# A change to a kernel

A Trainium2 kernel in raw Bass. Each change is traced through the code before it is run; then its result is given, and at the end why.

## The inputs

From the reference program:

~~~python
D_MODEL = 1024
BATCH = 1
SEQ = 256
DEPTH = 2
CHUNK = 64
WINDOW = 128
WINDOW_CHUNKS = WINDOW // CHUNK
EPS = 1e-6
NEG_INF = -1e30
N_Q_HEADS = 8
N_KV_HEADS = 2
HEAD_DIM = 64
ATTN_WIDTH = N_Q_HEADS * HEAD_DIM
KV_WIDTH = N_KV_HEADS * HEAD_DIM
GLA_HEADS = 4
GLA_WIDTH = D_MODEL - ATTN_WIDTH
GLA_HEAD_V = GLA_WIDTH // GLA_HEADS
GLA_KEY_WIDTH = GLA_WIDTH // 2
GLA_HEAD_K = GLA_KEY_WIDTH // GLA_HEADS
GATE_RANK = 16
GATE_TAU = 16.0
D_FF = 2816
IN_COLS = ATTN_WIDTH + 2 * KV_WIDTH + 2 * GLA_KEY_WIDTH + GLA_WIDTH + GATE_RANK + GLA_WIDTH
kernel_name = "hymba_swa_sink_gla_macaron"
_drawn_inputs = setup_inputs
def setup_inputs(seed: int = 0) -> dict:
    key = jax.random.key(seed)
    ks = jax.random.split(key, 24)
    nrm = lambda k, shape, scale: jax.random.normal(k, shape, jnp.float32) * scale
    gain = lambda k, shape: 1.0 + 0.02 * jax.random.normal(k, shape, jnp.float32)
    L, D, F = DEPTH, D_MODEL, D_FF
    return {
        "x": jax.random.normal(ks[0], (BATCH, SEQ, D), jnp.float32),
        "ffn1_norm": gain(ks[1], (L, D)),
        "ffn1_w_gate": nrm(ks[2], (L, D, F), D ** -0.5),
        "ffn1_w_up": nrm(ks[3], (L, D, F), D ** -0.5),
        "ffn1_w_down": nrm(ks[4], (L, F, D), F ** -0.5),
        "mix_norm": gain(ks[5], (L, D)),
        "w_in": nrm(ks[6], (L, D, IN_COLS), D ** -0.5),
        "attn_sinks": nrm(ks[7], (L, N_Q_HEADS), 0.5),
        "attn_out_norm": gain(ks[8], (L, ATTN_WIDTH)),
        "gla_gate_up": nrm(ks[9], (L, GATE_RANK, GLA_KEY_WIDTH), GATE_RANK ** -0.5),
        "gla_gate_bias": nrm(ks[10], (L, GLA_KEY_WIDTH), 0.1),
        "gla_out_norm": gain(ks[11], (L, GLA_HEAD_V)),
        "w_out": nrm(ks[12], (L, D, D), D ** -0.5),
        "ffn2_norm": gain(ks[13], (L, D)),
        "ffn2_w_gate": nrm(ks[14], (L, D, F), D ** -0.5),
        "ffn2_w_up": nrm(ks[15], (L, D, F), D ** -0.5),
        "ffn2_w_down": nrm(ks[16], (L, F, D), F ** -0.5),
        "final_norm": gain(ks[17], (D,)),
    }
def setup_inputs(seed=0):
    import zlib
    import numpy as np
    out = dict(_drawn_inputs(seed))
    spreads = {}
    factors = {'ffn1_norm': 3.634,
     'attn_out_norm': 13.384,
     'gla_gate_bias': 2.728,
     'gla_out_norm': 20.429,
     'ffn2_norm': 6.114,
     'final_norm': 8.248,
     'attn_sinks': 4.845}
    for name, (base, spread) in spreads.items():
        noise = np.random.default_rng([zlib.crc32(name.encode()), seed]).standard_normal(out[name].shape)
        drawn = base * np.exp(spread * noise) if base else spread * noise
        out[name] = __import__('jax').numpy.asarray(drawn.astype(out[name].dtype))
    for name, factor in factors.items():
        out[name] = (out[name] * factor).astype(out[name].dtype)
    return out
~~~

## The kernel

This version passes the check below. Parts that the changes do not touch are left out, as marked.

~~~python
from contextlib import ExitStack
import concourse.bass as bass
from concourse import mybir
F32 = mybir.dt.float32
F32R = mybir.dt.float32r
I32 = mybir.dt.int32
ALU = mybir.AluOpType
ACT = mybir.ActivationFunctionType
AX = mybir.AxisListType
P = 128
SEQ = 256
D = 1024
DEPTH = 2
KT = D // P
TT = SEQ // P
FF = 2816
UC = 256
GROUPS = FF // UC
FT = UC // P
CHUNK = 64
NCH = SEQ // CHUNK
HEADS = 8
HD = 64
# ... lines 24 to 28 left out
SLOT = KT * UC
# ... lines 30 to 44 left out
LU = 2 * FU + MU
FFN_TURN = (0, (FU + MU) // 3)
MIX_TURN = FU // 3
TURNS = LU // 3
PIECES = KT // 2
WO_K = [(0,), (1,), (2, 3), (4,), (5,), (6, 7)]
WIDTH = [SLOT, KT * WIDE] + [SLOT] * 7 + [D * len(ks) for ks in WO_K]
(M_KV, M_V1, M_Q0, M_Q1, M_QG, M_KG, M_V0, M_R0, M_R1, M_WO) = range(10)
# ... lines 53 to 62 stand in the diff
    ctx = ExitStack()
    with ctx:
        def sb(name, shape, dt=F32):
            return ctx.enter_context(nc.sbuf_tensor(name, shape, dt))
        def sem(name):
            return ctx.enter_context(nc.semaphore(name))
        raw = sb("raw", [P, 3, KT * WIDE])
        whi = sb("whi", [P, 3, KT * WIDE], F32R)
# ... lines 71 to 77 stand in the diff
        sqsum = sb("sqsum", [P, SEQ])
        sqsum_a = sb("sqsum_a", [P, SEQ])
        par = sb("par", [P, NPAR])
        gain0 = sb("gain0", [P, KT])
        cst = sb("cst", [P, NCST])
# ... lines 83 to 89 stand in the diff
        work = sb("work", [P, 4 * FT, SEQ])
        a32, s32, u32, h32 = (work[:, FT * i:FT * (i + 1), :] for i in range(4))
        mx = sb("mx", [P, HEADS, 2])
        h_parts = sb("h_parts", [P, 4, FT, SEQ], F32R)
        hhi = [h_parts[:, i] for i in range(2)]
        hlo = [h_parts[:, 2 + i] for i in range(2)]
        kv = sb("kv", [P, 2, SEQ])
        qT = sb("qT", [P, 4, SEQ])
        lr_tok = sb("lr_tok", [P, TT, RANK])
        glr = sb("glr", [RANK, SEQ])
        va = sb("va", [P, TT, P])
        z = sb("z", [P, 2, SEQ])
# ... lines 102 to 129 left out
        ps = [ctx.enter_context(nc.psum_tensor(f"ps{i}", [P, 512], F32)) for i in range(8)]
        acc = [ps[4 + i][:, :].rearrange("p (m t) -> p m t", m=2) for i in range(4)]
        def tiles(bank):
            return ps[bank][:, :].rearrange("p (m t) -> p m t", m=2)
# ... lines 134 to 145 left out
        s_x = [sem(f"x_loaded{p}") for p in range(KT // 2)]
        s_piece = [[sem(f"piece{u}_{p}") if u else s_x[p] for p in range(PIECES)] for u in range(3)]
        hi_piece, lo_piece = sem("hi_piece"), sem("lo_piece")
# ... lines 149 to 154 left out
        hi_done = sem("hi_done")
        lo_done = sem("lo_done")
        unit_done = sem("unit_done")
        acc_pair = sem("acc_pair")
        resid_up = sem("resid_up")
        xhi_done = sem("xhi_done")
# ... lines 161 to 167 stand in the diff
        rb_ps = sem("rb_ps")
        rb_done = sem("rb_done")
        a_done, silu_done, u_done, h_done, hhi_done, hlo_done = (
            sem(n) for n in ("a_done", "silu_done", "u_done", "h_done", "hhi_done", "hlo_done"))
# ... lines 172 to 186 left out
        asq_done, asum_done, ass_done, rA_ps = (
            sem(n) for n in ("asq_done", "asum_done", "ass_done", "rA_ps"))
        osq_done, oss_done, rG_ps = (
# ... lines 190 to 196 stand in the diff
            def load(slot, turn, src, width, shape):
                sp.wait_ge(lo_done, 3 * turn + slot - 2)
                sp.sem_inc(waits_met, 1)
                dst = raw[:, slot, 0:width]
                if shape:
                    dst = dst.rearrange(*shape[0], **shape[1])
                sp.dma_start(dst, src).then_inc(loaded[slot], 16)
            by_k = (("p (k c) -> p k c",), dict(k=KT))
            by_f = (("p (k c) -> p k c",), dict(k=FT))
            def up_unit(w, l, g):
                return w[bass.ds(l, 1), :, bass.ds(g * UC, UC)].rearrange("a (k p) c -> p (a k) c", p=P)
            def down_unit(w, l, g):
                return w[bass.ds(l, 1), bass.ds(g * UC, UC), :].rearrange("a (k p) c -> p (a k) c", p=P)
            def group0(f, l, turn):
                load(0, turn, up_unit(fg[f], l, 0), SLOT, by_k)
                load(1, turn, up_unit(fu[f], l, 0), SLOT, by_k)
            def group(f, l, g, turn):
                load(2, turn + g - 1, up_unit(fg[f], l, g), SLOT, by_k)
                load(0, turn + g, up_unit(fu[f], l, g), SLOT, by_k)
                load(1, turn + g, down_unit(fd[f], l, g - 1), SLOT, by_f)
            for u, (w, c) in enumerate(((fg[0], 0), (fu[0], 0), (fg[0], UC))):
                pieces = w[0, :, c:c + UC].rearrange("(k p) c -> p k c", p=P)
                for p in range(PIECES):
                    two = slice(2 * p, 2 * p + 2)
                    if u == 0:
                        sp.dma_start(resid[:, two, :], xt[:, two, :]).then_inc(s_x[p], 16)
                    if u == 0 and p == 0:
                        sp.dma_start(gain0[:, :], gain0_d).then_inc(s_gain0, 16)
                    sp.dma_start(raw[:, u, 0:SLOT].rearrange("p (k c) -> p k c", k=KT)[:, two, :],
# ... lines 226 to 232 stand in the diff
                sp.wait_ge(xlo_done, KT * (3 * l + 1))
                sp.sem_inc(waits_met, 1)
                sp.dma_start(par[:, :], par_d[bass.ds(l, 1), :, :].rearrange("a p n -> p (a n)")).then_inc(s_par, 16)
                with sp.Fori(2, GROUPS) as g:
                    group(0, l, g, t0)
                load(2, t0 + GROUPS - 1, down_unit(fd[0], l, GROUPS - 1), SLOT, by_f)
                tm = t0 + MIX_TURN
                wi = w_in[bass.ds(l, 1), :, :].rearrange("a (k p) c -> p (a k) c", p=P)
                cols = {M_KV: C_K, M_V1: C_VG + UC, M_QG: C_QG, M_KG: C_KG, M_V0: C_VG,
                        M_R0: C_RG, M_R1: C_RG + UC}
                for i in range(MU):
# ... lines 244 to 246 left out
                    elif i in PAIRED:
# ... lines 248 to 256 left out
                        sp.wait_ge(lo_done, 3 * (tm + i // 3) + i % 3 - 2)
                        sp.sem_inc(waits_met, 1)
                        sp.dma_start(*halves[0]).then_inc(half_loaded[i % 3], 16)
                        sp.dma_start(*halves[1]).then_inc(loaded[i % 3], 16)
# ... lines 261 to 266 left out
                    load(i % 3, tm + i // 3, src, WIDTH[i], shape)
                t1 = t0 + FFN_TURN[1]
                group0(1, l, t1)
# ... lines 270 to 282 stand in the diff
        def _(pe):
            def three(o, w_hi, w_lo, x_hi, x_lo, start, stop):
                pe.matmul(o, w_hi, x_hi, start=start, stop=False, skip_group_check=True)
                pe.matmul(o, w_hi, x_lo, start=False, stop=False, skip_group_check=True)
                return pe.matmul(o, w_lo, x_hi, start=False, stop=stop, skip_group_check=True)
            def split_ready(slot, turn):
                pe.wait_ge(lo_done, 3 * turn + slot + 1)
            def weights(slot, k, per, a, n):
                return (whi[:, slot, k * per + a:k * per + a + n], wlo[:, slot, k * per + a:k * per + a + n])
            def up_tile(o, slot, ft):
                for k in range(KT):
                    w_hi, w_lo = weights(slot, k, UC, ft * P, P)
                    last = three(o, w_hi, w_lo, xhi[:, k, :], xlo[:, k, :], k == 0, k == KT - 1)
                return last
            def up(slot, turn, bank):
# ... lines 298 to 300 left out
                last.then_inc(unit_done, 1)
            def down(slot, turn, hb, first):
                split_ready(slot, turn)
                for ft in range(FT):
                    for m in range(KT):
                        w_hi, w_lo = weights(slot, ft, D, m * P, P)
                        last = three(acc[m // 2][:, m % 2, :], w_hi, w_lo, hhi[hb][:, ft, :], hlo[hb][:, ft, :],
                                     first and ft == 0 and m % 2 == 0, False)
                last.then_inc(unit_done, 1)
            def finish(slot, turn, per_k, x_hi, x_lo, pairs):
                split_ready(slot, turn)
                for m in range(KT):
                    for n, (h, lo) in enumerate(zip(x_hi, x_lo)):
                        w_hi, w_lo = weights(slot, n, per_k, m * P, P)
                        last = three(acc[m // 2][:, m % 2, :], w_hi, w_lo, h, lo, False, n == len(x_hi) - 1)
                    if m == KT - 1:
                        last.then_inc(unit_done, 1)
                    elif m % 2:
                        last.then_inc(acc_pair, 1)
            def square_sums(v):
                pe.wait_ge(sqsum_done, v + 1)
                for t in range(TT):
                    last = pe.matmul(ps[3][:, t:t + 1], sqsum[:, t * P:(t + 1) * P], ones[:, 0:1],
                                     start=True, stop=True, skip_group_check=True)
                last.then_inc(ss_done, 1)
            def spread(o, call, y, n):
                pe.wait_ge(rs_step, RS * (call + 1))
                for i in range(n):
                    last = pe.matmul(o[i // 4][:, i % 4 * P:(i % 4 + 1) * P], y[:, i:i + 1].to_broadcast([P, P]), ident,
                                     start=True, stop=True, skip_group_check=True)
                return last
            def spread_r(call, y):
                spread([ps[3][:, 256:512]], call, y, TT).then_inc(rb_ps, 1)
            def up_pairs(bank, slot, v):
                for p in range(KT // 2):
                    for ft in range(FT):
                        for k in (2 * p, 2 * p + 1):
                            if ft == 0:
                                pe.wait_ge(xlo_done, KT * v + k + 1)
                            w_hi, w_lo = weights(slot, k, UC, ft * P, P)
# ... lines 341 to 363 stand in the diff
                split_ready(1, t)
                pe.wait_ge(resid_up, 4 * (v + 1))
                up_tile(tiles(7)[:, 0, :], 1, 0)
                square_sums(v)
                up_tile(tiles(7)[:, 1, :], 1, 1).then_inc(unit_done, 1)
            def ffn(f, l):
                t = l * TURNS + FFN_TURN[f]
                v = 3 * l + 2 * f
# ... lines 372 to 379 stand in the diff
                    pe.wait_ge(resid_up, 4 * (3 * l + 3))
                else:
                    pe.wait_ge(resid_up, 4 * (3 * l + 1))
                down(1, t + 1, 0, True)
                with pe.Fori(2, GROUPS) as g:
# ... lines 385 to 393 left out
            def project(i, t, o, between=None):
# ... lines 395 to 400 left out
                last.then_inc(unit_done, 1)
            def project_tokens(i, t, outs, between=None):
# ... lines 403 to 405 left out
                for tt in range(TT):
                    for k in range(KT):
                        w_hi, w_lo = weights(slot, k, per, 0, per)
# ... lines 409 to 412 left out
                last.then_inc(unit_done, 1)
            def scores(s, l):
                j, b, bank = s // 2, HD * (s % 2), 5 + s % 3
                if s >= 3:
                    pe.wait_ge(S_ev, HEADS * l + s - 2)
# ... lines 418 to 423 left out
            def turn_probs(s, l):
                bank = 5 + s % 3
                pe.wait_ge(pn_done, HEADS * l + s + 1)
                if s < 3:
                    pe.wait_ge(S_ev, HEADS * (l + 1))
                else:
                    pe.wait_ge(pt_ev, HEADS * l + s - 2)
# ... lines 431 to 433 left out
            def mix(l):
# ... lines 435 to 494 left out
                for j in range(4):
                    bank = (7, 5)[j // 2]
                    pe.wait_ge(pt_ev, HEADS * l + max(2 * j + 2, (6, 7)[j // 2]))
# ... lines 498 to 510 left out
                pe.wait_ge(pt_ev, HEADS * ev)
# ... lines 512 to 539 left out
                spread([ps[3][:, 256:512]], 5 * l + 2, rs_y, TT).then_inc(rA_ps, 1)
# ... lines 541 to 562 left out
                for i in range(M_WO, MU - 1):
# ... lines 564 to 570 left out
                    for n, k in enumerate(ks):
                        for m in range(KT):
                            w_hi, w_lo = weights(slot, n, D, m * P, P)
                            last = three(acc[m // 2][:, m % 2, :], w_hi, w_lo, mixhi[k], mixlo[k],
                                         k == 0 and m % 2 == 0, False)
                    last.then_inc(unit_done, 1)
                    if i == M_WO + 1:
                        pe.wait_ge(o_ev, 2 * ev)
                        spread([ps[1], ps[2]], 5 * l + 3, rs_y, 8).then_inc(rG_ps, 1)
# ... lines 580 to 582 left out
            pe.sem_inc(unit_done, ST)
            pe.wait_ge(s_set, 1)
            for _ in range(WARM):
                pe.matmul(ps[3][:, 0:P], ones[:, :], ones[:, :], start=True, stop=True, skip_group_check=True)
# ... lines 587 to 604 stand in the diff
                                         start=m == 2 and t == 0, stop=m == KT - 1, skip_group_check=True)
            last.then_inc(ss_done, 1)
            spread_r(5 * DEPTH, rs_y)
        @block.scalar
        def _(act):
            def split_hi(slot, turn, width=SLOT, halves=False):
                act.wait_ge(loaded[slot], 16 * turn)
                act.wait_ge(unit_done, ST + 3 * turn + slot - 2)
                r, h, _ = split_views(slot, width, halves)
                nc.scalar.activation(h, r, ACT.Copy).then_inc(hi_done, 1)
            def first_hi(u, p):
                act.wait_ge(s_piece[u][p], 16 if u else 32)
                c = slice(2 * p * UC, (2 * p + 2) * UC)
                nc.scalar.activation(whi[:, u, c], raw[:, u, c], ACT.Copy
                                     ).then_inc(hi_piece if p < PIECES - 1 else hi_done, 1)
            def gains(v, gain):
                for p in range(KT // 2):
                    act.wait_ge(resid_up, 4 * v + p + 1)
                    for m in (2 * p, 2 * p + 1):
                        nc.scalar.activation(xhi[:, m, :], resid[:, m, :], ACT.Copy,
                                             scale=gain[:, m:m + 1]).then_inc(xhi_done, 1)
            def squares():
                for half in range(2):
                    four = slice(4 * half, 4 * half + 4)
                    nc.scalar.activation(sq[:, four, :], resid[:, four, :], ACT.Square).then_inc(sq_done, 1)
# ... lines 630 to 632 left out
            def h_hi(hb, n, turn=None):
                act.wait_ge(h_done, n + 1)
                if turn is not None:
                    act.wait_ge(unit_done, ST + 3 * turn + 2)
                nc.scalar.activation(hhi[hb][:, :, :], h32[:, :, :], ACT.Copy).then_inc(hhi_done, 1)
            def ffn(f, l, after):
# ... lines 639 to 641 left out
                nc.scalar.activation(unread[:, :], ones[:, 0:2], ACT.Silu).then_inc(table_in, 1)
# ... lines 643 to 657 left out
            def mix(l):
# ... lines 659 to 665 left out
                def v_out(i, outs):
                    act.wait_ge(unit_done, ST + 3 * t + i + 1)
# ... lines 668 to 674 left out
                act.wait_ge(rs_step, RS * (5 * l + 2))
                act.wait_ge(unit_done, ST + 3 * t + M_V1 + 1)
# ... lines 677 to 682 left out
                nc.scalar.copy(va[:, :, :].rearrange("p a b -> p (a b)"), ps[3][:, 0:2 * P]).then_inc(va_ev, 1)
# ... lines 684 to 711 left out
                def probs_out(s):
                    act.wait_ge(pt_ps, HEADS * l + s + 1)
                    nc.scalar.copy(PT[:, s, :], ps[5 + s % 3][:, 0:3 * P]).then_inc(pt_ev, 1)
# ... lines 715 to 727 stand in the diff
                    nc.scalar.copy(at32[:, 2 * b:2 * b + 2, :], tiles((7, 5)[b])).then_inc(at_ev, 1)
                    act.wait_ge(at_ev, 2 * l + b + 1)
                    nc.scalar.activation(sq[:, 2 * b:2 * b + 2, :], at32[:, 2 * b:2 * b + 2, :],
# ... lines 731 to 739 left out
                for b in range(2):
                    act.wait_ge(o_ps, 2 * l + b + 1)
                    nc.scalar.copy(o32[:, b:4:2, :], tiles(1 + b)).then_inc(o_ev, 1)
# ... lines 743 to 750 left out
                for b in range(2):
                    act.wait_ge(am_done, 4 * l + b + 3)
                    mixed_hi(xhi[:, 4 + 2 * b:6 + 2 * b, :], o32[:, 2 * b:2 * b + 2, :])
                split_mix(14)
            act.wait_ge(s_set, SETS)
            nc.scalar.activation(unread[:, :], ones[:, 0:2], ACT.Copy).then_inc(table_in, 1)
            act.wait_ge(s_gain0, 16)
            for p in range(PIECES):
                act.wait_ge(s_x[p], 32)
                for m in (2 * p, 2 * p + 1):
                    nc.scalar.activation(xhi[:, m, :], resid[:, m, :], ACT.Copy,
                                         scale=gain0[:, m:m + 1]).then_inc(xhi_done, 1)
                first_hi(0, p)
# ... lines 764 to 770 stand in the diff
                    split_hi(1, t0 + MIX_TURN, WIDTH[1])
                    act.wait_ge(s_par, 16 * (l + 1))
                    gains(3 * l + 1, par[:, G_MIX:G_MIX + KT])
                ffn(0, l, to_mixer)
                mix(l)
                t1 = t0 + FFN_TURN[1]
                split_hi(0, t1)
                split_hi(1, t1)
                gains(3 * l + 2, par[:, G_FFN2:G_FFN2 + KT])
# ... lines 780 to 786 stand in the diff
                        split_hi(2, t0 + TURNS)
                        squares()
                ffn(1, l, to_next)
            v = 3 * DEPTH
            for p in range(KT // 2):
                act.wait_ge(resid_up, 4 * v + p + 1)
                nc.scalar.activation(sq[:, 2 * p:2 * p + 2, :], resid[:, 2 * p:2 * p + 2, :],
                                     ACT.Square).then_inc(sq_done, 1)
            for m in range(KT):
                nc.scalar.activation(work[:, m, :], resid[:, m, :], ACT.Copy,
                                     scale=par[:, G_NEXT + m:G_NEXT + m + 1]).then_inc(scaled_done, 1)
        @block.vector
        def _(dve):
            def split_lo(slot, turn, width=SLOT, halves=False):
                dve.wait_ge(hi_done, 3 * turn + slot + 1)
                r, h, lo = split_views(slot, width, halves)
                nc.vector.tensor_tensor(lo, r, h.bitcast(F32), ALU.subtract).then_inc(lo_done, 1)
            def gain_lo(v, m, gain):
                dve.wait_ge(xhi_done, KT * v + m + 1)
                nc.vector.scalar_tensor_tensor(out=xlo[:, m, :], in0=resid[:, m, :], scalar=gain[:, m:m + 1],
                                               in1=xhi[:, m, :].bitcast(F32), op0=ALU.mult, op1=ALU.subtract
                                               ).then_inc(xlo_done, 1)
            def first_lo(u, p):
                if p < PIECES - 1:
                    dve.wait_ge(hi_piece, (PIECES - 1) * u + p + 1)
                else:
                    dve.wait_ge(hi_done, u + 1)
                c = slice(2 * p * UC, (2 * p + 2) * UC)
                nc.vector.tensor_tensor(wlo[:, u, c], raw[:, u, c], whi[:, u, c].bitcast(F32), ALU.subtract
                                        ).then_inc(lo_piece if p < PIECES - 1 else lo_done, 1)
            def residual(v, last_unit, scale, gain):
                for p in range(KT // 2):
                    if p < 3:
                        dve.wait_ge(acc_pair, 3 * (v - 1) + p + 1)
                    else:
                        dve.wait_ge(unit_done, ST + last_unit + 1)
                    x = resid[:, 2 * p:2 * p + 2, :]
                    nc.vector.scalar_tensor_tensor(out=x, in0=acc[p], scalar=scale, in1=x,
                                                   op0=ALU.mult, op1=ALU.add).then_inc(resid_up, 1)
                    if p and gain is not None:
                        gain_lo(v, 2 * p - 2, gain)
                        gain_lo(v, 2 * p - 1, gain)
                if gain is not None:
                    gain_lo(v, KT - 2, gain)
# ... lines 831 to 857 stand in the diff
                dve.wait_ge(sum_step, steps + 2)
                nc.vector.tensor_tensor(sqsum[:, :], sq[:, 0, :], sq[:, 1, :], ALU.add).then_inc(sqsum_done, 1)
            def norm_b(v):
                dve.wait_ge(rb_ps, v + 1)
                nc.vector.tensor_copy(rB[:, :], ps[3][:, 256:512]).then_inc(rb_done, 1)
            def r_tiles(n):
                return rB[:, :].unsqueeze(1).to_broadcast([P, n, SEQ])
            def gate_out(n, unit, bank=0):
                dve.wait_ge(unit_done, ST + unit + 1)
                nc.vector.tensor_tensor(a32[:, :, :], tiles(bank), r_tiles(2), ALU.mult).then_inc(a_done, 1)
            def up_out(n, unit, bank=1):
                dve.wait_ge(unit_done, ST + unit + 1)
                nc.vector.tensor_tensor(u32[:, :, :], tiles(bank), r_tiles(2), ALU.mult).then_inc(u_done, 1)
                dve.wait_ge(u_done, n + 1)
                dve.wait_ge(silu_done, n + 1)
                nc.vector.tensor_tensor(h32[:, :, :], s32[:, :, :], u32[:, :, :], ALU.mult).then_inc(h_done, 1)
# ... lines 874 to 901 left out
            def mix(l):
                t = l * TURNS + MIX_TURN
                v = 3 * l + 1
                ev = l + 1
                def split_mix(i):
# ... lines 907 to 913 stand in the diff
                norm_b(v)
                dve.wait_ge(rb_done, v + 1)
                done(M_KV)
                nc.vector.tensor_tensor(kv[:, :, :], tiles(0), r_tiles(2), ALU.mult).then_inc(kv_ev, 1)
                split_mix(4)
                dve.wait_ge(lr_ps, ev)
                nc.vector.tensor_copy(glr[:, :], ps[3][0:RANK, 0:SEQ]).then_inc(lr_ev, 1)
                def q_out(half, bank):
                    nc.vector.scalar_tensor_tensor(out=qT[:, 2 * half:2 * half + 2, :], in0=tiles(bank),
                                                   scalar=HD ** -0.5, in1=r_tiles(2), op0=ALU.mult, op1=ALU.mult
# ... lines 924 to 929 left out
                def biased(s):
                    dve.wait_ge(sc_ps, HEADS * l + s + 1)
# ... lines 932 to 941 left out
                for j in range(2):
                    nc.vector.tensor_tensor_scan(bb[:, j, :], keep[:, :], la[:, j, :], 0.0,
                                                 ALU.mult, ALU.add).then_inc(b_done, 1)
# ... lines 945 to 952 left out
                def maxima(half):
                    h = slice(4 * half, 4 * half + 4)
                    n = 2 * l + half
                    dve.wait_ge(S_ev, HEADS * l + 4 * half + 4)
# ... lines 957 to 962 left out
                    nc.vector.tensor_scalar(nm[:, h, :], mx[:, h, :], -1.0, None, ALU.mult).then_inc(nm_done, 1)
                    nc.vector.tensor_tensor(ds[:, h, :], sink[:, h, :], mx[:, h, :], ALU.subtract
                                            ).then_inc(ds_done, 1)
                def normalised(half):
                    h = slice(4 * half, 4 * half + 4)
                    n = 2 * l + half
                    dve.wait_ge(es_done, n + 1)
                    nc.vector.tensor_tensor(Lt[:, h, :], L[:, h, :], es[:, h, :], ALU.add).then_inc(inv_step, 1)
                    dve.wait_ge(inv_step, 2 * n + 1)
                    nc.vector.reciprocal(Li[:, h, :], Lt[:, h, :]).then_inc(inv_step, 1)
                    dve.wait_ge(inv_step, 2 * n + 2)
                    for s in range(4 * half, 4 * half + 4):
                        for tt, a, w in BLOCKS:
                            e = nc.vector.tensor_scalar(S[:, s, a:a + w], S[:, s, a:a + w], Li[:, s, tt:tt + 1],
                                                        None, ALU.mult)
                        e.then_inc(pn_done, 1)
                done(M_QG)
                nc.vector.scalar_tensor_tensor(out=qe[:, :, :], in0=tiles(1), scalar=DK ** -0.5, in1=r_tiles(2),
                                               op0=ALU.mult, op1=ALU.mult).then_inc(qg_ev, 1)
# ... lines 982 to 986 left out
                nc.vector.tensor_tensor(qe[:, :, :], qe[:, :, :], eb[:, :, :], ALU.mult).then_inc(qe_done, 1)
                split_mix(7)
                done(M_KG)
                nc.vector.tensor_tensor(kg[:, :, :], tiles(2), r_tiles(2), ALU.mult).then_inc(kg_ev, 1)
                for s in range(6, HEADS):
                    biased(s)
                maxima(1)
                dve.wait_ge(enb_done, ev)
                dve.wait_ge(kg_ev, ev)
                nc.vector.tensor_tensor(ke[:, :, :], kg[:, :, :], enb[:, :, :], ALU.mult).then_inc(ke_done, 1)
# ... lines 997 to 1008 stand in the diff
                       for c in range(3)]
                nc.vector.tensor_copy(Sta[:, 0, :, :], upd[0]).then_inc(st_done, 1)
                for c in (1, 2):
                    dve.wait_ge(st_done, 5 * l + 2 * c - 1)
                    for j in range(2):
                        new = upd[c][:, j, :]
                        last_token = (c + 1) * CHUNK - 1
                        nc.vector.scalar_tensor_tensor(out=Sta[:, c, j, :], in0=Sta[:, c - 1, j, :],
                                                       scalar=eb[:, j, last_token:last_token + 1], in1=new,
# ... lines 1018 to 1024 stand in the diff
                rsqrt(5 * l + 2, ps[3][:, 0:TT], TT, 512, rs_y[:, 0:TT])
                done(M_R0)
                nc.vector.tensor_tensor(sg[:, 0:2, :], tiles(0), r_tiles(2), ALU.mult).then_inc(rg_ev, 1)
                dve.wait_ge(rA_ps, ev)
                for b in range(2):
                    for j in (2 * b, 2 * b + 1):
                        e = nc.vector.scalar_tensor_tensor(out=at32[:, j, :], in0=at32[:, j, :],
                                                           scalar=par[:, G_ATT + j:G_ATT + j + 1],
                                                           in1=ps[3][:, 256:512], op0=ALU.mult, op1=ALU.mult)
# ... lines 1034 to 1045 left out
                nc.vector.tensor_tensor(sg[:, 2:4, :], tiles(0), r_tiles(2), ALU.mult).then_inc(rg_ev, 1)
                split_mix(11)
                dve.wait_ge(sg_done, 2 * ev)
                nc.vector.scalar_tensor_tensor(out=o32[:, :, :].rearrange("p a b -> p (a b)"),
# ... lines 1050 to 1052 left out
                                               op0=ALU.mult, op1=ALU.mult).then_inc(og_done, 1)
# ... lines 1054 to 1056 left out
                for b in range(2):
                    o = o32[:, 2 * b:2 * b + 2, :]
                    nc.vector.tensor_tensor(o, o, tiles(1 + b), ALU.mult).then_inc(am_done, 1)
# ... lines 1060 to 1064 left out
            nc.vector.memset(ones[:, :], 1.0).then_inc(s_set, 1)
# ... lines 1066 to 1072 left out
            for p in range(PIECES):
                dve.wait_ge(s_x[p], 32)
                for m in (2 * p, 2 * p + 1):
                    gain_lo(0, m, gain0)
                first_lo(0, p)
            dve.sem_inc(resid_up, KT // 2)
# ... lines 1079 to 1086 stand in the diff
                    split_lo(0, t0 + MIX_TURN, WIDTH[0])
                    dve.wait_ge(s_par, 16 * (l + 1))
# ... lines 1089 to 1106 stand in the diff
            residual(v, 3 * DEPTH * TURNS - 1, 0.5, None)
            dve.wait_ge(ss_done, v + 1)
# ... lines 1109 to 1135 stand in the diff
        return np.ascontiguousarray(g.reshape(-1, P).T)
    x = np.ascontiguousarray(a["x"][0].T.reshape(KT, P, SEQ).transpose(1, 0, 2))
    par = np.zeros((DEPTH, P, NPAR), np.float32)
    for l in range(DEPTH):
        par[l, :, G_MIX:G_MIX + KT] = tiles(a["mix_norm"][l])
        par[l, :, G_FFN2:G_FFN2 + KT] = tiles(a["ffn2_norm"][l])
        par[l, :, G_NEXT:G_NEXT + KT] = tiles(a["ffn1_norm"][l + 1] if l + 1 < DEPTH else a["final_norm"])
        att = a["attn_out_norm"][l].reshape(2, 4, HD)
        par[l, :, G_ATT:G_ATT + 4] = att.transpose(0, 2, 1).reshape(P, 4)
        par[l, :, G_BIAS:G_BIAS + 2] = tiles(a["gla_gate_bias"][l])
# ... lines 1146 to 1162 left out
def kernel(**inputs):
# ... lines 1164 to 1169 left out
    weights = ["ffn1_w_gate", "ffn2_w_gate", "ffn1_w_up", "ffn2_w_up", "ffn1_w_down", "ffn2_w_down", "w_in", "w_out"]
# ... lines 1171 to 1180 left out
~~~

## The check

Each version is built for the chip and then run in the instruction-level simulator with its race detector on. The run must end, and the outputs must be finite and agree with the reference within bounds. A version can fail by a data race, a semaphore race, a deadlock, NaN or inf, wrong values, a read of memory that it has not written, or a refusal by the build. The simulator fills memory that was never written with NaN and refuses most reads of bytes that still belong to an earlier tile. The race detector takes semaphore waits and drains, with what follows from them, as order. Queue order serves between TensorE's matmuls and transposes, except in the row-tile case below; on another engine it does not order a compute instruction's write after an earlier compute instruction's read, whatever the distance. It also counts as data races, when nothing orders them, two engines on one PSUM bank and 32-partition quadrant, reads included; two matmuls from different row tiles of one tiling mode into one bank and quadrant; and two Pool instructions in which different Q7 cores both read or both write the same 16 partitions, the cores being counted from each operand's start partition. A wait on an engine's compute instruction covers its earlier compute instructions. Most reads of SBUF or PSUM bytes last written under another tensor's name are refused, padding included.

## Change 1, to the kernel above

~~~diff
--- before.py
+++ after.py
@@ -53,10 +53,9 @@
 PAIRED = [M_Q0, M_Q1, M_WO, M_WO + 1, M_WO + 2]
 BLOCKS = ((1, 64, 192), (0, 256, 128))
 ST = 1
-WARM = 12
+WARM = 14
 SETS = 4
-RS = 12
-MAGIC = float(0x5F3759DF)
+RS = 5
 def head(s):
     return s // 2 + 4 * (s % 2)
 def trunk(nc, xt, par_d, gain0_d, cst_d, fg, fu, fd, w_in, w_out, out):
@@ -71,7 +70,7 @@
         wlo = sb("wlo", [P, 3, KT * WIDE], F32R)
         resid = sb("resid", [P, KT, SEQ])
         rs_v = sb("rs_v", [P, 8])
-        rs_t = sb("rs_t", [P, 8], I32)
+        rs_a = sb("rs_a", [P, 8])
         xhi = sb("xhi", [P, KT, SEQ], F32R)
         xlo = sb("xlo", [P, KT, SEQ], F32R)
         sq = sb("sq", [P, KT, SEQ])
@@ -83,7 +82,6 @@
         ones = sb("ones", [P, P])
         unread = sb("unread", [P, 2])
         keep = sb("keep", [P, SEQ])
-        rs_a = sb("rs_a", [P, 8])
         rs_y = sb("rs_y", [P, 8])
         rcol = sb("rcol", [P, TT])
         rB = sb("rB", [P, SEQ])
@@ -161,7 +159,7 @@
         xlo_done = sem("xlo_done")
         sq_done = sem("sq_done")
         sum_step = sem("sum_step")
-        pool_step = sem("pool_step")
+        r_copied = sem("r_copied")
         sqsum_done = sem("sqsum_done")
         ss_done = sem("ss_done")
         rs_step = sem("rs_step")
@@ -190,7 +188,8 @@
             sem(n) for n in ("osq_done", "oss_done", "rG_ps"))
         am_done, mhi_done, mlo_done = sem("am_done"), sem("mhi_done"), sem("mlo_done")
         scaled_done = sem("scaled_done")
-        s_fin, s_out = sem("fin"), sem("stored")
+        s_fin = [sem(f"fin{p}") for p in range(KT // 2)]
+        s_out = sem("stored")
         block = ctx.enter_context(nc.Block())
         @block.sync
         def _(sp):
@@ -226,7 +225,7 @@
                                  pieces[:, two, :]).then_inc(s_piece[u][p], 16)
                 if u == 1:
                     sp.dma_start(cst[:, :], cst_d).then_inc(s_cst, 16)
-            with sp.Fori(0, DEPTH) as l:
+            for l in range(DEPTH):
                 t0 = l * TURNS
                 load(0, t0 + 1, up_unit(fu[0], l, 1), SLOT, by_k)
                 load(1, t0 + 1, down_unit(fd[0], l, 0), SLOT, by_f)
@@ -270,13 +269,11 @@
                 with sp.Fori(1, GROUPS) as g:
                     group(1, l, g, t1)
                 load(2, t1 + GROUPS - 1, down_unit(fd[1], l, GROUPS - 1), SLOT, by_f)
-                with sp.If(l < DEPTH - 1):
-                    nxt = nc.s_assert_within(l + 1, 1, DEPTH - 1,
-                                             skip_runtime_bounds_check_because="the branch is taken for l < DEPTH - 1")
-                    group0(0, nxt, t0 + TURNS)
-                    load(2, t0 + TURNS, up_unit(fg[0], nxt, 1), SLOT, by_k)
+                if l < DEPTH - 1:
+                    group0(0, l + 1, t0 + TURNS)
+                    load(2, t0 + TURNS, up_unit(fg[0], l + 1, 1), SLOT, by_k)
             for m in range(KT // 2):
-                sp.wait_ge(s_fin, m + 1)
+                sp.wait_ge(s_fin[m], 1)
                 sp.dma_start(out[:, 2 * m:2 * m + 2, :], sq[:, 2 * m:2 * m + 2, :]).then_inc(s_out, 16)
             sp.wait_ge(s_out, 16 * (KT // 2))
         @block.tensor
@@ -341,23 +338,53 @@
                             last = three(tiles(bank)[:, ft, :], w_hi, w_lo, xhi[:, k, :], xlo[:, k, :],
                                          k == 0 and ft == 0, k == KT - 1)
                 last.then_inc(unit_done, 1)
+            def keep_warm():
+                for _ in range(2):
+                    pe.matmul(ps[3][:, 0:P], ones[:, :], ones[:, :], start=True, stop=True, skip_group_check=True)
             def first_group():
-                for u, bank in enumerate((2, 7)):
-                    for p in range(PIECES):
-                        if p < PIECES - 1:
-                            pe.wait_ge(lo_piece, (PIECES - 1) * u + p + 1)
-                        else:
-                            split_ready(u, 0)
+                def gate_hi(p):
+                    if p < PIECES - 1:
+                        pe.wait_ge(hi_piece, p + 1)
+                    else:
+                        pe.wait_ge(hi_done, 1)
+                    for k in (2 * p, 2 * p + 1):
+                        pe.wait_ge(xhi_done, k + 1)
                         for ft in range(FT):
-                            for k in (2 * p, 2 * p + 1):
-                                if u == 0 and ft == 0:
-                                    pe.wait_ge(xlo_done, k + 1)
-                                w_hi, w_lo = weights(u, k, UC, ft * P, P)
-                                last = three(tiles(bank)[:, ft, :], w_hi, w_lo, xhi[:, k, :], xlo[:, k, :],
-                                             k == 0 and ft == 0, k == KT - 1)
-                        if u == 1 and p == 1:
-                            square_sums(0)
-                    last.then_inc(unit_done, 1)
+                            pe.matmul(tiles(2)[:, ft, :], weights(0, k, UC, ft * P, P)[0], xhi[:, k, :],
+                                      start=k == 0 and ft == 0, stop=False, skip_group_check=True)
+                def gate_lo(p):
+                    for k in (2 * p, 2 * p + 1):
+                        pe.wait_ge(xlo_done, k + 1)
+                        for ft in range(FT):
+                            pe.matmul(tiles(2)[:, ft, :], weights(0, k, UC, ft * P, P)[0], xlo[:, k, :],
+                                      start=False, stop=False, skip_group_check=True)
+                    if p < PIECES - 1:
+                        pe.wait_ge(lo_piece, p + 1)
+                    else:
+                        split_ready(0, 0)
+                    for k in (2 * p, 2 * p + 1):
+                        for ft in range(FT):
+                            last = pe.matmul(tiles(2)[:, ft, :], weights(0, k, UC, ft * P, P)[1], xhi[:, k, :],
+                                             start=False, stop=k == KT - 1, skip_group_check=True)
+                    return last
+                for p in range(PIECES):
+                    gate_hi(p)
+                    keep_warm()
+                    if p:
+                        gate_lo(p - 1)
+                        keep_warm()
+                gate_lo(PIECES - 1).then_inc(unit_done, 1)
+                for p in range(PIECES):
+                    if p < PIECES - 1:
+                        pe.wait_ge(lo_piece, PIECES - 1 + p + 1)
+                    else:
+                        split_ready(1, 0)
+                    for ft in range(FT):
+                        for k in (2 * p, 2 * p + 1):
+                            w_hi, w_lo = weights(1, k, UC, ft * P, P)
+                            last = three(tiles(7)[:, ft, :], w_hi, w_lo, xhi[:, k, :], xlo[:, k, :],
+                                         k == 0 and ft == 0, k == KT - 1)
+                last.then_inc(unit_done, 1)
             def begin_ffn(v, t):
                 split_ready(0, t)
                 up_pairs(2, 0, v)
@@ -372,8 +399,13 @@
                 grp = (2 * l + f) * GROUPS
                 split_ready(2, t)
                 up_tile(tiles(0)[:, 0, :], 2, 0)
-                spread_r(5 * l + 4 * f, rs_y)
+                if l == 0 and f == 0:
+                    square_sums(0)
+                else:
+                    spread_r(5 * l + 4 * f, rs_y)
                 up_tile(tiles(0)[:, 1, :], 2, 1).then_inc(unit_done, 1)
+                if l == 0 and f == 0:
+                    spread_r(0, rs_y)
                 up(0, t + 1, 1)
                 pe.wait_ge(hlo_done, grp + 1)
                 if f:
@@ -587,18 +619,18 @@
             pe.wait_ge(s_set, SETS)
             first_group()
             pe.wait_ge(s_cst, 16)
-            with pe.Fori(0, DEPTH) as l:
+            for l in range(DEPTH):
                 ffn(0, l)
                 mix(l)
                 begin_ffn(3 * l + 2, l * TURNS + FFN_TURN[1])
                 ffn(1, l)
-                with pe.If(l < DEPTH - 1):
+                if l < DEPTH - 1:
                     begin_ffn(3 * (l + 1), (l + 1) * TURNS)
             for p in range(1, KT // 2):
                 if p == 1:
                     pe.wait_ge(sqsum_done, 3 * DEPTH + 1)
                 else:
-                    pe.wait_ge(sq_done, 2 * (3 * DEPTH - 1) + p + 1)
+                    pe.wait_ge(sq_done, 6 * DEPTH + p + 1)
                 for t in range(TT):
                     for m in (2 * p, 2 * p + 1):
                         last = pe.matmul(ps[3][:, t:t + 1], sq[:, m, t * P:(t + 1) * P], ones[:, 0:1],
@@ -715,13 +747,11 @@
                 exps(0)
                 split_mix(8)
                 exps(1)
-                for s in range(4):
+                for s in range(HEADS):
                     probs_out(s)
                 act.wait_ge(ket_ps, ev)
                 nc.scalar.copy(ket[:, :, :].rearrange("p a b -> p (a b)"), ps[1][:, :]).then_inc(ket_ev, 1)
                 v_out(M_V0, [ps[0][:, 0:UC], ps[0][:, UC:2 * UC]])
-                for s in range(4, HEADS):
-                    probs_out(s)
                 split_mix(9)
                 for b in range(2):
                     act.wait_ge(pv_ps, 2 * l + b + 1)
@@ -764,7 +794,8 @@
             for u in (1, 2):
                 for p in range(PIECES):
                     first_hi(u, p)
-            with act.Fori(0, DEPTH) as l:
+            squares()
+            for l in range(DEPTH):
                 t0 = l * TURNS
                 def to_mixer():
                     split_hi(0, t0 + MIX_TURN, WIDTH[0])
@@ -780,7 +811,7 @@
                 split_hi(2, t1)
                 squares()
                 def to_next():
-                    with act.If(l < DEPTH - 1):
+                    if l < DEPTH - 1:
                         split_hi(0, t0 + TURNS)
                         split_hi(1, t0 + TURNS)
                         gains(3 * l + 3, par[:, G_NEXT:G_NEXT + KT])
@@ -831,27 +862,25 @@
                     gain_lo(v, KT - 1, gain)
             def rsqrt(call, sums, n, count, y):
                 base = RS * call
-                v, t, a = rs_v[:, 0:n], rs_t[:, 0:n], rs_a[:, 0:n]
+                v, a = rs_v[:, 0:n], rs_a[:, 0:n]
                 def then(k, ins):
                     ins.then_inc(rs_step, 1)
                     if k < RS:
                         dve.wait_ge(rs_step, base + k)
                 then(1, nc.vector.tensor_scalar(v, sums, 1.0 / count, EPS, ALU.mult, ALU.add))
-                then(2, nc.vector.tensor_scalar(t, v.bitcast(I32), 1, None, ALU.logical_shift_right))
-                then(3, nc.vector.tensor_scalar(y.bitcast(I32), t, -1.0, MAGIC, ALU.mult, ALU.add))
-                for k in (4, 7, 10):
-                    then(k, nc.vector.tensor_tensor(a, y, y, ALU.mult))
-                    then(k + 1, nc.vector.scalar_tensor_tensor(out=a, in0=a, scalar=-0.5, in1=v,
-                                                               op0=ALU.mult, op1=ALU.mult))
-                    then(k + 2, nc.vector.scalar_tensor_tensor(out=y, in0=a, scalar=1.5, in1=y,
-                                                               op0=ALU.add, op1=ALU.mult))
+                then(2, nc.gpsimd.tensor_scalar(y, v, -0.5, None, ALU.pow))
+                then(3, nc.vector.tensor_tensor(a, y, y, ALU.mult))
+                then(4, nc.vector.scalar_tensor_tensor(out=a, in0=a, scalar=-0.5, in1=v,
+                                                       op0=ALU.mult, op1=ALU.mult))
+                then(5, nc.vector.scalar_tensor_tensor(out=y, in0=a, scalar=1.5, in1=y,
+                                                       op0=ALU.add, op1=ALU.mult))
             def norm_r(v, call, y):
                 dve.wait_ge(ss_done, v + 1)
                 rsqrt(call, ps[3][:, 0:TT], TT, D, y[:, 0:TT])
             def flat(a, b):
                 return sq[:, a:b, :].rearrange("p m t -> p (m t)")
             def sum_squares(v, steps):
-                dve.wait_ge(sq_done, 2 * v)
+                dve.wait_ge(sq_done, 2 * (v + 1))
                 nc.vector.tensor_tensor(flat(0, 4), flat(0, 4), flat(4, 8), ALU.add).then_inc(sum_step, 1)
                 dve.wait_ge(sum_step, steps + 1)
                 nc.vector.tensor_tensor(flat(0, 2), flat(0, 2), flat(2, 4), ALU.add).then_inc(sum_step, 1)
@@ -907,7 +936,7 @@
                     split_lo(i % 3, t + i // 3, WIDTH[i], halves=i in (M_Q0, M_Q1))
                 def done(i):
                     dve.wait_ge(unit_done, ST + 3 * t + i + 1)
-                sum_squares(v, 7 * l)
+                sum_squares(v, 7 * l + 2)
                 split_mix(2)
                 norm_r(v, 5 * l + 1, rcol)
                 split_mix(3)
@@ -997,12 +1026,12 @@
                 dve.wait_ge(eend_done, ev)
                 nc.vector.tensor_tensor(kend[:, :, :], kg[:, :, :], bd[:, :, :], ALU.mult).then_inc(kend_done, 1)
                 normalised(0)
+                normalised(1)
                 for b in range(2):
                     dve.wait_ge(A_ps, 2 * l + b + 1)
                     dve.sem_inc(waits_met, 1)
                     nc.vector.copy_predicated(AT[:, 4 * b:4 * b + 4, :], mask.unsqueeze(1).to_broadcast([P, 4, P]),
                                               ps[3 + b][:, :].rearrange("p (a t) -> p a t", a=4)).then_inc(A_ev, 1)
-                normalised(1)
                 split_mix(8)
                 dve.wait_ge(upd_ps, ev)
                 upd = [ps[(6, 4, 6)[c]][:, c // 2 * 2 * P:(c // 2 + 1) * 2 * P].rearrange("p (j n) -> p j n", j=2)
@@ -1018,7 +1047,7 @@
                                                        op0=ALU.mult, op1=ALU.add).then_inc(st_done, 1)
                 dve.wait_ge(asq_done, 2 * ev)
                 nc.vector.tensor_tensor(flat(0, 2), flat(0, 2), flat(2, 4), ALU.add).then_inc(sum_step, 1)
-                dve.wait_ge(sum_step, 7 * l + 3)
+                dve.wait_ge(sum_step, 7 * l + 5)
                 nc.vector.tensor_tensor(sqsum_a[:, :], sq[:, 0, :], sq[:, 1, :], ALU.add).then_inc(asum_done, 1)
                 split_mix(9)
                 dve.wait_ge(ass_done, ev)
@@ -1079,8 +1108,9 @@
             for u in (1, 2):
                 for p in range(PIECES):
                     first_lo(u, p)
+            sum_squares(0, 0)
             dve.wait_ge(s_cst, 16)
-            with dve.Fori(0, DEPTH) as l:
+            for l in range(DEPTH):
                 t0 = l * TURNS
                 t1 = t0 + FFN_TURN[1]
                 def to_mixer():
@@ -1089,18 +1119,18 @@
                     residual(3 * l + 1, 3 * (t0 + MIX_TURN) - 1, 0.5, par[:, G_MIX:G_MIX + KT])
                     split_lo(1, t0 + MIX_TURN, WIDTH[1])
                 def to_next():
-                    with dve.If(l < DEPTH - 1):
+                    if l < DEPTH - 1:
                         split_lo(0, t0 + TURNS)
                         residual(3 * l + 3, 3 * (t0 + TURNS) - 1, 0.5, par[:, G_NEXT:G_NEXT + KT])
                         split_lo(1, t0 + TURNS)
-                        sum_squares(3 * l + 3, 7 * l + 5)
+                        sum_squares(3 * l + 3, 7 * l + 7)
                         split_lo(2, t0 + TURNS)
                 ffn(0, l, 3 * l, to_mixer)
                 mix(l)
                 split_lo(0, t1)
                 residual(3 * l + 2, 3 * t1 - 1, 1.0, par[:, G_FFN2:G_FFN2 + KT])
                 split_lo(1, t1)
-                sum_squares(3 * l + 2, 7 * l + 3)
+                sum_squares(3 * l + 2, 7 * l + 5)
                 split_lo(2, t1)
                 ffn(1, l, 3 * l + 2, to_next)
             v = 3 * DEPTH
@@ -1109,27 +1139,25 @@
             rsqrt(5 * DEPTH, ps[3][:, 0:TT], TT, D, rs_y[:, 0:TT])
             dve.wait_ge(rb_ps, v + 1)
             dve.wait_ge(scaled_done, KT)
-            for p in range(KT // 2):
+            nc.vector.tensor_copy(rB[:, :], ps[3][:, 256:512]).then_inc(r_copied, 1)
+            for p in range(KT // 2 - 1):
                 nc.vector.tensor_tensor(sq[:, 2 * p:2 * p + 2, :], work[:, 2 * p:2 * p + 2, :],
                                         ps[3][:, 256:512].unsqueeze(1).to_broadcast([P, 2, SEQ]),
-                                        ALU.mult).then_inc(s_fin, 1)
+                                        ALU.mult).then_inc(s_fin[p], 1)
         @block.gpsimd
         def _(pool):
             def add(o, a, b):
                 return nc.gpsimd.tensor_tensor(o, a, b, ALU.add)
             def flat(a, b):
                 return sq[:, a:b, :].rearrange("p m t -> p (m t)")
-            for p in range(KT // 2):
-                pool.wait_ge(s_x[p], 32)
-                x = resid[:, 2 * p:2 * p + 2, :]
-                nc.gpsimd.tensor_tensor(sq[:, 2 * p:2 * p + 2, :], x, x, ALU.mult).then_inc(pool_step, 1)
-            for p in (1, 2, 3):
-                pool.wait_ge(pool_step, 3 + p)
-                add(flat(0, 2), flat(0, 2), flat(2 * p, 2 * p + 2)).then_inc(pool_step, 1)
-            pool.wait_ge(pool_step, 7)
-            add(sqsum[:, :], sq[:, 0, :], sq[:, 1, :]).then_inc(sqsum_done, 1)
-            pool.wait_ge(sq_done, 2 * (3 * DEPTH - 1) + 2)
+            pool.wait_ge(sq_done, 6 * DEPTH + 2)
             add(flat(2, 4), flat(0, 2), flat(2, 4)).then_inc(sqsum_done, 1)
+            pool.wait_ge(scaled_done, KT)
+            pool.wait_ge(ss_done, 3 * DEPTH + 1)
+            pool.wait_ge(r_copied, 1)
+            nc.gpsimd.tensor_tensor(sq[:, KT - 2:KT, :], work[:, KT - 2:KT, :],
+                                    rB[:, :].unsqueeze(1).to_broadcast([P, 2, SEQ]), ALU.mult
+                                    ).then_inc(s_fin[KT // 2 - 1], 1)
 def _layouts(a):
     import numpy as np
     def tiles(g):
~~~

### Trace

1. Diff in order.
 - Constants: `WARM = 14`, `RS = 5`, `MAGIC` gone.
 - Tensors: `rs_t` removed, `rs_a` moved. Semaphores: `pool_step` out, `r_copied` in, `s_fin` becomes four semaphores.
 - Sync: `Fori` and `If` become Python loops; stores wait on `s_fin[m]`.
 - PE: `first_group` is reordered with `keep_warm` into `ps[3]`; `square_sums(0)` and `spread_r(0, rs_y)` move into the first `ffn`; the last `sq_done` threshold changes.
 - ACT: `probs_out` runs 0 to 7 before the `ket` copy; a `squares()` is added before the loop.
 - DVE: `rsqrt` is rewritten with one `nc.gpsimd` instruction; `sum_squares(0, 0)` is added; step bases move; `normalised(1)` moves; the ending copies `rB` and multiplies three pairs.
 - Pool: the old square sum is removed; the last output pair is added.

2. Are the `sq_done` counts right? Each `squares()` gives 2. It is now called for v = 0 to 5, giving 12 = `6 * DEPTH`. `sum_squares` waits for `2 * (v + 1)`: 2 at v = 0, 4 at v = 1, 12 at v = 5. The final four Square activations give 13 to 16. Pool waits for 14 and PE for 12 + p + 1, which is 15 and 16 for p = 2 and 3. All agree.

3. Is `sum_step` consistent? v = 0 starts at 0 and gives 2. The mixer at l = 0 starts at 2 and gives 4; the attention sum gives 5, which is `7 * l + 5`. v = 2 starts at 5 and gives 7. v = 3 starts at `7 * l + 7` = 7 and gives 9. The mixer at l = 1 starts at 7 + 2 = 9. The chain has no gap. `sqsum_done` has one increment per v, with Pool's final add as the seventh, matching `3 * DEPTH + 1`.

4. `first_group`: does the gate accumulate properly? In `gate_hi(0)`, k = 0 and ft = 0 has `start=True` on bank 2. That clears the bank's bits, so ft = 1 overwrites its own half as the Trainium skill's PSUM page describes. Every later matmul has `start=False`. For p = 1, `gate_hi` waits `hi_piece` 2 and `xhi_done` 3 and 4; `gate_lo(0)` waits `xlo_done` 1 and 2 and `lo_piece` 1. For p = 3, it is `hi_done` 1 and then `split_ready(0, 0)`, `lo_done` 1. All three products are still made. The up unit waits `lo_piece` 4, 5, 6 and then `lo_done` 2. `keep_warm` writes bank 3 from `ones`, set by the DVE memset and covered by `s_set` ≥ `SETS`.

5. Does moving `square_sums(0)` block anything? PE issues it after half of unit 2. It needs `sqsum_done` 1, from DVE's `sum_squares(0, 0)`, which follows `first_lo(2, 3)` and needs ACT's `squares()` after its `first_hi` calls. Neither waits on that PE point. PE then finishes the tile and `spread_r(0, rs_y)` waits `rs_step` for 5 steps. So everything downstream depends on `rsqrt` supplying exactly five ordered steps.

6. `rsqrt` by hand, call 0, base 0. `then(1, nc.vector.tensor_scalar(v, sums, ...))` writes `rs_v` on DVE and increments `rs_step`. Then `dve.wait_ge(rs_step, base + k)` makes DVE wait for 1. Next is `then(2, nc.gpsimd.tensor_scalar(y, v, -0.5, None, ALU.pow))`. This reads `rs_v` and writes `rs_y` on the Pool engine. Its operands are SBUF, so Pool's lack of PSUM access is no obstacle. The exponent as such is right: v to the power -0.5, followed by one Newton step.

7. What holds the Pool instruction until `rs_v` is written? The only wait between the two is `dve.wait_ge(rs_step, base + 1)`, which is a wait of the vector engine. The Trainium skill's architecture page says each engine has its own instruction stream and program counter, and that engines synchronise only through semaphores. A wait on DVE's stream therefore holds nothing on Pool's. No `pool.wait_ge(rs_step, ...)` appears anywhere: the Pool block's printed waits are on `sq_done`, `scaled_done`, `ss_done` and `r_copied`, and all belong to the ending. The read of `rs_v` is unordered against DVE's write.

8. Does a later step or call close it? After the pow, DVE waits for `rs_step` ≥ 2, which would order DVE's read of `y` after a properly counted Pool write. It does not order Pool's read of `v` after step 1. At call 1 (base 5) the Pool write of `y` has nothing ordering it after PE's earlier read of `rs_y` in `spread`, and the read of `v` nothing after the new write at step 6. With eleven calls (5 per layer and the last), Pool could execute several pows back to back. Its increments would then meet `rs_step` thresholds meant for DVE steps, a semaphore race as well, and early pows would read `rs_v` before anything wrote it.

9. Could the instruction's place in the vector function supply the order? `nc.gpsimd` names the Pool engine whichever function calls it. If the builder keeps the instruction where Pool's stream never goes, `rs_step` sticks at 1 and DVE waits for 2 for ever. The printed lines do not show which happens. Neither reading supplies the missing wait.

10. Mixer order: DVE's `normalised(1)` needs only `es_done`, from `exps(1)` on ACT ahead of the `probs_out` calls. ACT now waits `pt_ps` for s = 4 to 7 before copying `ket`. If PE needed `ket_ev` before `turn_probs(4)` this would stall, but those PE lines are left out, so nothing is concluded.

11. Ending: DVE copies `rB` after `rb_ps` and increments `r_copied`; Pool waits for it before reading. Pool's write to `sq[:, 6:8, :]` follows `ss_done` 7, which covers PE's reads of it. `work` is complete at `scaled_done` = `KT`. Each store waits on its own `s_fin[m]`, with `s_fin[3]` from Pool. This closes.

12. Weighing: the count changes are consistent. The Pool pow lacks any wait for its input or for release of its output, on every one of its calls. A data race on `rs_v` and `rs_y` is the forecast met first, with the semaphore race, an unwritten read or a hang as lesser alternatives depending on how the instruction is placed.

Verdict before the run: it fails with a data race (chance of passing: 6 in 100).

### Result

The version was refused by the build.

~~~text
AssertionError: tensor_scalar on nc.gpsimd: op0=pow and op1=bypass must each be one of bypass, add, subtract, mult, max, min, is_equal, is_gt, is_ge, is_le, is_lt, the Pool engine's TENSOR_SCALAR op set (neuron-cc: NCC_IXCG966 "Instruction engine check failed (Pool)"; a bit-vector op pair is a Vector-engine-only form there, NCC_IBIR766). not_equal and the bit-vector ops run on nc.vector.tensor_scalar; divide, pow, mod and abs_max on neither engine's tensor_scalar
  line 1128, in _: ffn(0, l, 3 * l, to_mixer)
  line 910, in ffn: norm_r(v, 5 * l + 4 * f, rs_y)
  line 879, in norm_r: rsqrt(call, ps[3][:, 0:TT], TT, D, y[:, 0:TT])
  line 871, in rsqrt: then(2, nc.gpsimd.tensor_scalar(y, v, -0.5, None, ALU.pow))
~~~

## Trying a fix

The build refuses `then(2, nc.gpsimd.tensor_scalar(y, v, -0.5, None, ALU.pow))`: `pow` is outside Pool's listed ops, and the message says that neither engine's `tensor_scalar` takes it. So step 6 errs in accepting the operation, and moving the call to `nc.vector` would not help. Steps 7 and 8 point at the same line's second fault: no wait on Pool's own stream orders it against DVE's writes of `rs_v` or PE's reads of `rs_y`. The change set both off by replacing the seed and three refinements with five steps. A repair that keeps `rsqrt` on DVE has to supply a legal seed in DVE's stream, enough Newton steps for it, and a matching `RS`. The earlier shift, `MAGIC` seed and three three-step refinements give 3 + 9 = 12 and need `rs_t` again. No other printed line uses `ALU.pow`.

~~~diff
--- before.py
+++ after.py
@@ -56,5 +56,6 @@
 WARM = 14
 SETS = 4
-RS = 5
+RS = 12
+MAGIC = float(0x5F3759DF)
 def head(s):
     return s // 2 + 4 * (s % 2)
@@ -71,4 +72,5 @@
         resid = sb("resid", [P, KT, SEQ])
         rs_v = sb("rs_v", [P, 8])
+        rs_t = sb("rs_t", [P, 8], I32)
         rs_a = sb("rs_a", [P, 8])
         xhi = sb("xhi", [P, KT, SEQ], F32R)
@@ -863,5 +865,5 @@
             def rsqrt(call, sums, n, count, y):
                 base = RS * call
-                v, a = rs_v[:, 0:n], rs_a[:, 0:n]
+                v, t, a = rs_v[:, 0:n], rs_t[:, 0:n], rs_a[:, 0:n]
                 def then(k, ins):
                     ins.then_inc(rs_step, 1)
@@ -869,10 +871,12 @@
                         dve.wait_ge(rs_step, base + k)
                 then(1, nc.vector.tensor_scalar(v, sums, 1.0 / count, EPS, ALU.mult, ALU.add))
-                then(2, nc.gpsimd.tensor_scalar(y, v, -0.5, None, ALU.pow))
-                then(3, nc.vector.tensor_tensor(a, y, y, ALU.mult))
-                then(4, nc.vector.scalar_tensor_tensor(out=a, in0=a, scalar=-0.5, in1=v,
-                                                       op0=ALU.mult, op1=ALU.mult))
-                then(5, nc.vector.scalar_tensor_tensor(out=y, in0=a, scalar=1.5, in1=y,
-                                                       op0=ALU.add, op1=ALU.mult))
+                then(2, nc.vector.tensor_scalar(t, v.bitcast(I32), 1, None, ALU.logical_shift_right))
+                then(3, nc.vector.tensor_scalar(y.bitcast(I32), t, -1.0, MAGIC, ALU.mult, ALU.add))
+                for k in (4, 7, 10):
+                    then(k, nc.vector.tensor_tensor(a, y, y, ALU.mult))
+                    then(k + 1, nc.vector.scalar_tensor_tensor(out=a, in0=a, scalar=-0.5, in1=v,
+                                                               op0=ALU.mult, op1=ALU.mult))
+                    then(k + 2, nc.vector.scalar_tensor_tensor(out=y, in0=a, scalar=1.5, in1=y,
+                                                               op0=ALU.add, op1=ALU.mult))
             def norm_r(v, call, y):
                 dve.wait_ge(ss_done, v + 1)
~~~

Every step of `rsqrt` is again a DVE instruction of a form that the passing kernel built, and each waits for the one before. The waits in `spread` and on ACT scale with `RS`, so 12 stays consistent, and `rs_t` only returns space used before. The counts and the ending of the change hold by the trace. The open risk is the mixer order: `probs_out(4)` to `probs_out(7)` now precede the `ket` copy, and the matching PE lines are left out. Chance of passing: 80 in 100.

The patched version passed the check.

The run confirms that the build now accepts `rsqrt` and that the rest of the change passes with it, including the mixer order that the forecast left open; the patched version was not run on a chip. The patch cures the fault for the check. It gives up the five-step `rsqrt` with its step on Pool; the loops, `first_group` and the ending stay as changed.

## Why change 1 failed

The rule that decides the case comes from the message: the build accepts an elementwise instruction on an engine only if each operation is in that engine's set for that instruction form. The assertion is raised while the first `ffn` of the vector block is being written, before any wait is examined. Before the change, `rsqrt` used only shift, multiply and add forms on `nc.vector`, which take these operations.

On a chip. The build refuses this version, so no program exists and nothing reaches a chip.

The trace in hindsight. Step 6 went wrong. It checked the memory of the operands and the arithmetic, and called the exponent "right", but took for granted that Pool's `tensor_scalar` accepts the operation. The code gave a warning: the `rsqrt` of the kernel before the change reached the same value through a shift, a magic constant and three Newton rounds on `nc.vector`. That was a reason to doubt the new operation, though the list itself stands only in the message.

Steps 7 and 8 saw a second fault: `dve.wait_ge(rs_step, base + k)` is a wait on DVE's stream, and none of Pool's printed waits is on `rs_step`. If Pool's stream reached the line, a race would follow, but this was not run; the patched version has no Pool instruction there, so it lacks the fault. One detail of step 8 is false: call 1 is `norm_r(v, 5 * l + 1, rcol)`, so its Pool write goes to `rcol`, and PE's earlier read of `rs_y` does not bear on that call. The refusal comes before any race could be detected, so step 12's forecast of a data race met first was wrong. Step 9's hang was not run either. The mixer order that step 10 left open passed in the patched version. Step 1 errs in a small point that does not bear on the refusal: `spread_r` for call 0 already stood in `ffn`, and the change only moves it behind the second `up_tile`.

To carry over. When a change moves an elementwise step to another engine or gives it a new ALU operation, check that the engine's form of that instruction accepts the operation before tracing its waits; here `pow` in a `tensor_scalar` was refused on Pool and, by the message, is no better on Vector.
